# A change to a kernel

A Trainium2 kernel in raw Bass. Each change is traced through the code before it is run; then its result is given, and at the end why.

## The inputs

From the reference program:

~~~python
D_MODEL = 1024
BATCH = 1
SEQ = 512
DEPTH = 2
N_META = 16
D_MIX = D_MODEL
LRU_WIDTH = D_MIX // 2
LRU_HEADS = 8
LRU_HEAD_DIM = LRU_WIDTH // LRU_HEADS
CONV_WIDTH = 4
LRU_C = 8.0
MLA_HEADS = 8
QK_NOPE = 64
QK_ROPE = 32
V_DIM = (D_MIX - LRU_WIDTH) // MLA_HEADS
Q_LORA = 3 * D_MODEL // 8
KV_LORA = D_MODEL // 4
IN_COLS = 2 * LRU_WIDTH + Q_LORA + KV_LORA + QK_ROPE
D_FF = 11 * D_MODEL // 4
ROPE_THETA = 10000.0
Q_BLOCK = 128
EPS = 1e-6
kernel_name = 'hymba_rglru_mla_macaron_sandwich'
~~~

The reference program's inputs, by name, type and shape:

~~~text
x: float32 [1, 512, 1024]
meta_tokens: float32 [16, 1024]
ffn1_pre_g: float32 [2, 1024]
ffn1_w_gate: float32 [2, 1024, 2816]
ffn1_w_up: float32 [2, 1024, 2816]
ffn1_w_down: float32 [2, 2816, 1024]
ffn1_post_g: float32 [2, 1024]
mix_pre_g: float32 [2, 1024]
w_in: float32 [2, 1024, 1696]
lru_conv_w: float32 [2, 4, 512]
lru_conv_b: float32 [2, 512]
lru_w_a: float32 [2, 8, 64, 64]
lru_b_a: float32 [2, 512]
lru_w_x: float32 [2, 8, 64, 64]
lru_b_x: float32 [2, 512]
lru_lambda: float32 [2, 512]
mla_q_norm_g: float32 [2, 384]
mla_w_uq: float32 [2, 384, 768]
mla_kv_norm_g: float32 [2, 256]
mla_w_ukv: float32 [2, 256, 1024]
lru_out_g: float32 [2, 512]
mla_out_g: float32 [2, 512]
w_out: float32 [2, 1024, 1024]
mix_post_g: float32 [2, 1024]
ffn2_pre_g: float32 [2, 1024]
ffn2_w_gate: float32 [2, 1024, 2816]
ffn2_w_up: float32 [2, 1024, 2816]
ffn2_w_down: float32 [2, 2816, 1024]
ffn2_post_g: float32 [2, 1024]
~~~

## The kernel

This version passes the check below. Parts that the changes do not touch are left out, as marked.

~~~python
from contextlib import ExitStack
import numpy as np
import concourse.bass as bass
from concourse import mybir
F32 = mybir.dt.float32
F32R = mybir.dt.float32r
BF16 = mybir.dt.bfloat16
ALU = mybir.AluOpType
ACT = mybir.ActivationFunctionType
AX = mybir.AxisListType
P = 128
EPS = 1e-6
LRU_C = 8.0
N_META = 16
SEQ = 512
T = N_META + SEQ
# ... lines 17 to 20 left out
W = 512
WC = W // P
HEADS = 8
NOPE = 64
ROPE = 32
VD = 64
QL = 384
QC = QL // P
KVL = 256
KVC = KVL // P
ROPE_THETA = 10000.0
RING = 4
MASKED = -1e30
PARAMS = [
    ("ffn1_pre_g", DC), ("ffn1_post_g", DC), ("mix_pre_g", DC), ("mix_post_g", DC),
    ("ffn2_pre_g", DC), ("ffn2_post_g", DC), ("lru_conv_w", CONV * WC), ("lru_conv_b", WC),
    ("lru_b_a", WC), ("lru_b_x", WC), ("lru_lambda", WC), ("mla_q_norm_g", QC),
    ("mla_kv_norm_g", KVC), ("lru_out_g", WC), ("mla_out_g", WC),
]
PCOL = {}
NPAR = 0
# ... lines 42 to 51 stand in the diff
STAT_AFTER = {2: 2, 3: 7}
ACT_ORDER = {
    0: {(0, 0): [("hi", 0)], (0, 3): [("hi", 1)], (0, 8): [("hi", 2)], (1, 1): [("hi", 3)],
        (1, 4): [("pre", 0)]},
    2: {(0, 3): [("out", 6), ("hi", 0)], (0, 6): [("hi", 1)], (0, 8): [("out", 7), ("hi", 2)],
        (1, 2): [("hi", 3)], (1, 4): [("pre", 0)]},
    3: {(-1, 6): [("hi", 0)], (0, 0): [("out", 5)], (0, 3): [("out", 6)], (0, 4): [("hi", 1)],
        (0, 7): [("out", 7)], (0, 8): [("hi", 2)], (1, 1): [("hi", 3)], (1, 3): [("pre", 0)]},
# ... lines 60 to 63 left out
def build_program(nc, a, out, depth, d_ff):
    FC = d_ff // P
    FH = FC // 2
    MAXT = max(FH, DC)
# ... lines 68 to 70 left out
    slot0 = []
# ... lines 72 to 77 left out
    U = {}
# ... lines 79 to 102 left out
    def trimmed(b):
        return b >= NB - 2
    def unit_q(b, hd):
        return U[b, "q"] + hd
    def pair_of(u):
        return PAIR_OF[u]
    def free_for(u):
        return NTH[u] + 1
# ... lines 111 to 116 stand in the diff
        last = DC - 1 - lead
        per = [last + 1 - lead + (k - lead) for k in split]
        first = DC - split[b]
        if m < first:
# ... lines 121 to 126 left out
    def out_slot(b, m):
        return slot0[b] + (S_OUT + m if b % 3 == 1 else 2 * FC + 2 * m + 1)
# ... lines 129 to 134 left out
    with ExitStack() as ctx:
        def sem(name):
            return ctx.enter_context(nc.semaphore(name))
# ... lines 138 to 147 left out
        CH = T * 4
# ... lines 149 to 155 left out
        whi = sb("whi", [P, RING, MAXT * P], F32R)
        wlo = sb("wlo", [P, RING, MAXT * P], F32R)
# ... lines 158 to 161 left out
        consts = sb("consts", [P, NCONST], F32)
# ... lines 163 to 182 left out
        ylh = over("ylh", [P, WC, T], F32R, xr_at)
        gr_at = off[0]
        gr = over("gr", [P, WC, T], F32)
        xc = over("xc", [P, WC, T], F32)
# ... lines 187 to 189 left out
        vt = over("vt", [P, 5, HEADS * VD], F32, xch_at)
# ... lines 191 to 203 left out
        ckvh = over("ckvh", [P, KVC, T], F32R)
        ckvl = over("ckvl", [P, KVC, T], F32R)
        assert 4 * HEADS * VD * 4 + HEADS * VD * 4 <= 2 * QC * CH
        prob = [over(f"prob{i}", [P, T], F32, z_at + c * CH) for i, c in enumerate((0, 1, 3))]
        probT = [over(f"probT{i}", [P, 5 * P], F32, z_at + 4 * CH + i * 5 * P * 4) for i in range(3)]
        prob.append(over("prob3", [P, T], F32, z_at + 4 * CH + 3 * 5 * P * 4))
        assert 5 * CH + 3 * 5 * P * 4 <= (QC + 3 * KVC) * CH
        ropet = [over("ropet0", [P, T], F32, z_at + 2 * CH), over("ropet1", [P, T], F32)]
        kt_of = [sb_at(f"kt{i}", at, [P, 4, T], F32) for i, at in enumerate((xh_at, xl_at))]
        qt_of = [sb_at(f"qt{i}", at + 4 * CH, [P, 4, T], F32) for i, at in enumerate((xh_at, xl_at))]
        f_mix = [sb_at(f"f_mix{i}", at, [P, WC, T], F32) for i, at in enumerate((gr_at, ig_at))]
# ... lines 215 to 223 left out
        def pair(i):
            return ps[:, i * 1024:(i + 1) * 1024]
        ident = consts[:, C_ID:C_ID + P]
        ones = consts[:, C_ONE:C_ONE + P]
# ... lines 228 to 233 stand in the diff
        def toks(t2, trim):
            return t2[:, N_META:T] if trim else t2[:, 0:T]
        def span(trim, s):
            return (N_META + s * (SEQ // 2), SEQ // 2) if trim else (s * HALF, HALF)
        def half(t2, trim, s):
            t0, nt = span(trim, s)
            return t2[:, t0:t0 + nt]
# ... lines 241 to 248 left out
        def bank(u, trim, s):
            c0 = pair_of(u) * 1024 + s * 512
            return ps[:, c0:c0 + span(trim, s)[1]]
# ... lines 252 to 264 left out
        raw_full = [sem(f"raw_full{i}") for i in range(RING)]
        hi_ready = sem("hi_ready")
        lo_ready = sem("lo_ready")
        slots_used = sem("slots_used")
        psum_free = [sem(f"psum_free{i}") for i in range(4)]
        act_chain = sem("act_chain")
        dve_chain = sem("dve_chain")
# ... lines 272 to 308 left out
        gelu_ready = sem("gelu_ready")
# ... lines 310 to 312 left out
        rs_lru = sem("rs_lru")
        yn_ready = sem("yn_ready")
        ylh_ready = sem("ylh_ready")
# ... lines 316 to 318 left out
        v_mm = sem("v_mm")
# ... lines 320 to 322 left out
        s0_max = sem("s0_max")
        s0_exp = sem("s0_exp")
        t0_mm = sem("t0_mm")
# ... lines 326 to 329 left out
        prob_ready = sem("prob_ready")
# ... lines 331 to 350 left out
        NQ = 4
# ... lines 352 to 358 left out
        def place(e):
            hd, i = e // NQ, e % NQ
            return 2 * 1024 if i == NQ - 1 else (3 * hd + i) % 4 * 512
        def before(e):
            hd, i = e // NQ, e % NQ
            if i == NQ - 1:
                return e - NQ if hd else None
            n = 3 * hd + i - 4
            return n // 3 * NQ + n % 3 if n >= 0 else None
        def score_cols(e):
            c0, nk = place(e), keys_of(e % NQ + 1)
            if e % NQ < NQ - 1:
                return ps[:, c0:c0 + nk]
            return ps[:, c0:c0 + 1024].rearrange("p (a b) -> p a b", a=2)[:, :, 0:HALF]
        def turned_cols(e):
            return ps[:, place(e):place(e) + (e % NQ + 2) * P]
        def meta_turned(c, n):
            return ps[0:N_META, 3 * 512 + c:3 * 512 + c + n]
        def block_of(j):
            return (0, N_META) if j == 0 else (N_META + (j - 1) * P, P)
        def n_meta_layers(l):
            return l
        block = ctx.enter_context(nc.Block())
# ... lines 382 to 388 stand in the diff
                l, s0 = b // 3, slot0[b]
                if b % 3 == 1:
                    for n in range(S_OUT):
                        if n < S_GATE:
                            src = a["w_in"][l, n]
                        elif n == S_GATE:
                            src = a["w_gates"][l]
                        elif n < S_K:
                            src = a["w_in"][l, n - 1]
                        elif n == S_K:
                            src = a["w_k"][l]
                        elif n < S_V:
                            src = a["w_q"][l, n - S_Q]
                        else:
# ... lines 403 to 408 stand in the diff
                            sp.dma_start(ropet[0][:, :], a["rope"][0]).then_inc(rope0_in, 16)
                    with sp.Fori(0, DC // 4) as j:
                        for m in range(4):
                            load(s0 + S_OUT + m, a["w_out"][l, j * 4 + m], j * 4)
                else:
                    name = "ffn1" if b % 3 == 0 else "ffn2"
                    with sp.Fori(0, FC // 2) as j:
# ... lines 416 to 418 left out
                    with sp.Fori(0, DC // 2) as j:
# ... lines 420 to 422 left out
            for s in range(2):
                for k in range(DC):
                    sp.wait_ge(h_ready, seam_n(NB - 1, s, k))
                    sp.dma_start(out[k][:, s * (SEQ // 2):(s + 1) * (SEQ // 2)], half(h[:, k, :], True, s))\
                        .then_inc(out_done, 16)
            sp.wait_ge(out_done, 16 * 2 * DC)
        @block.gpsimd
        def _(pool):
            def lo(n, adv=0):
                pool.wait_ge(hi_ready, n + 1 + adv)
# ... lines 433 to 437 left out
                ins.then_inc(lo_ready, 1)
# ... lines 439 to 466 left out
            for b in range(NB):
                seam(b)
                lo_run(slot0[b] + RING, slot0[b + 1] if b + 1 < NB else NSLOT)
        @block.scalar
        def _(act):
            chain = Chain(act, act_chain)
            act.dma_start(par[:, :, :], a["params"]).then_inc(par_in, 16)
            for i, (s, k0, nk) in enumerate(H_PARTS):
# ... lines 475 to 477 left out
                if i == 0:
                    act.dma_start(consts[:, :], a["consts"]).then_inc(consts_in, 16)
            def tables(i):
                act.add_instruction(mybir.InstLoadActFuncSet(name=nc.get_next_instruction_name(),
                                                             act_func_set_id=i, ins=[], outs=[]))
# ... lines 483 to 488 stand in the diff
                nc.scalar.activation(halves(dst, trim), unit(u, trim), ACT.Ln, scale=1.0 / n,
                                     bias=eps).then_inc(psum_free[pair_of(u)], 1)
                act.wait_ge(psum_free[pair_of(u)], read_out(u))
                return nc.scalar.activation(toks(dst, trim), toks(dst, trim), ACT.Exp, scale=-0.5, bias=bias)
            def rms_ln_half(dst, u, n, trim, s):
                return nc.scalar.activation(half(dst, trim, s), bank(u, trim, s), ACT.Ln, scale=1.0 / n,
                                            bias=eps)
            def operand_half(b, k, s):
                l, trim = b // 3, b > 0 and trimmed(b - 1)
                g = ("ffn1_pre_g", "mix_pre_g", "ffn2_pre_g")[b % 3]
                if b == 0:
                    for i, (hs, k0, _) in enumerate(H_PARTS):
# ... lines 501 to 504 left out
                nc.scalar.activation(half(xh[:, k, :], trim, s), half(h[:, k, :], trim, s), ACT.Copy,
                                     scale=col(g, l, k)).then_inc(xh_ready, 1)
# ... lines 507 to 511 left out
            def rs_pre_half(b, s):
# ... lines 513 to 517 left out
                else:
                    ln.then_inc(psum_free[pair_of(u)], 1)
                    act.wait_ge(psum_free[pair_of(u)], read_out(u))
# ... lines 521 to 524 left out
            def output_chunk(b, m):
                trim, u = trimmed(b), U[b, "out"] + m
                act.wait_ge(slots_used, slot_used(out_slot(b, m)))
# ... lines 528 to 531 left out
                nc.scalar.activation(halves(f(b, m), trim), unit(u, trim), ACT.Copy,
                                     scale=post_gain(b, m)).then_inc(psum_free[pair_of(u)], 1)
            def output_half(b, m, s):
# ... lines 535 to 537 left out
                else:
                    act.wait_ge(slots_used, slot_used(out_slot(b, m)))
# ... lines 540 to 542 left out
                ins = nc.scalar.activation(half(f(b, m), trim, s), bank(u, trim, s), ACT.Copy,
                                           scale=post_gain(b, m))
                if s == 1:
                    ins.then_inc(psum_free[pair_of(u)], 1)
# ... lines 547 to 579 left out
            nc.scalar.activation(small[:, 0:depth * WC], small[:, 0:depth * WC], ACT.Exp,
                                 scale=-1.0).then_inc(setup_exp, 1)
            def ffn(b):
                s0, f0 = slot0[b], (b // 3 * 2 + b % 3 // 2) * FC
                u0, trim = U[b, "gu"], b > 0 and trimmed(b - 1)
                def hidden(m, it=0):
                    adv = it * RING
                    ug = u0 + 2 * m
                    mm = m + 2 * it
                    act.wait_ge(psum_free[pair_of(ug)], read_out(ug) + it)
                    nc.scalar.activation(toks(tmp[2], trim), toks(tmp[0], trim), ACT.Silu).then_inc(silu_ready, 1)
                    hi(s0 + 2 * m + RING, adv)
                    act.wait_ge(hid_ready, f0 + mm + 1)
                    nc.scalar.activation(toks(hidh[:, mm, :], trim), toks(tmp[3], trim),
                                         ACT.Copy).then_inc(hidh_ready, 1)
# ... lines 595 to 607 left out
            def mixer(b):
# ... lines 609 to 611 left out
                for c in range(WC):
                    act.wait_ge(xc_ready, WC * l + c + 1)
                    nc.scalar.activation(xch[:, c, :], xc[:, c, :], ACT.Copy).then_inc(xch_ready, 1)
# ... lines 615 to 617 left out
                for g, dst in enumerate((rg, ig)):
                    for c in range(WC):
# ... lines 620 to 622 left out
                        else:
                            act.wait_ge(slots_used, slot_used(s0 + S_GATE))
                        nc.scalar.activation(halves(dst[:, c, :], False), unit(u, False), ACT.Tanh,
                                             scale=0.5, bias=half_b[:, l, g, c:c + 1])\
                            .then_inc(psum_free[pair_of(u)], 1)
                    hi(s0 + 10 + g)
                for c in range(QC):
                    u = U[b, "cq"] + c
                    act.wait_ge(psum_free[pair_of(u)], read_out(u))
                    nc.scalar.activation(cqh[:, c, :], cq[:, c, :], ACT.Copy,
                                         scale=col("mla_q_norm_g", l, c)).then_inc(cqh_ready, 1)
                for c in range(WC):
                    u = U[b, "gate"] + c
                    A, nA = decay[:, 0, l, c:c + 1], decay[:, 1, l, c:c + 1]
                    act.wait_ge(psum_free[pair_of(u)], read_out(u))
# ... lines 638 to 641 left out
                hi(s0 + 12)
                hi(s0 + 13)
# ... lines 644 to 646 left out
                hi(s0 + 14)
                act.wait_ge(stat_mix, 3 * l + 2)
                inv_rms(tmp[3], U[b, "statkv"], KVL).then_inc(rs_kv, 1)
                for c in range(KVC):
                    act.wait_ge(ckvn_ready, KVC * l + c + 1)
                    nc.scalar.activation(ckvh[:, c, :], ckv[:, c, :], ACT.Copy,
                                         scale=col("mla_kv_norm_g", l, c)).then_inc(ckvh_ready, 1)
                hi(s0 + 15)
                for c in range(WC):
                    act.wait_ge(lru_c, WC * l + c + 1)
                    nc.scalar.activation(rg[:, c, :], rg[:, c, :], ACT.Sqrt, scale=0.25)\
                        .then_inc(lru_root, 1)
                for n in (16, 17, 18):
                    hi(s0 + n)
                act.wait_ge(sel_mm, l + 1)
# ... lines 662 to 672 stand in the diff
                        act.wait_ge(k_mm, (HEADS // 2 - 1) * l + i + 1)
                    else:
                        act.wait_ge(slots_used, slot_used(s0 + S_K))
                    nc.scalar.activation(halves(kt(2 * i)[0:NOPE], False), unit(u, False)[0:NOPE],
                                         ACT.Copy)
                    nc.scalar.activation(halves(kt(2 * i + 1)[NOPE:P], False), unit(u, False)[NOPE:P],
# ... lines 679 to 709 stand in the diff
                    if e >= 2 and copied_by_act((e - 2) % NQ + 1):
                        transposed_copy_act(l, e - 2)
                    if e < ITEMS:
                        E, i = ITEMS * l + e, e % NQ + 1
                        dst = prob[e % 4][:, 0:keys_of(i)] if i < NQ else halves(prob[e % 4], False)
# ... lines 715 to 727 stand in the diff
                        nc.scalar.activation(tmp[i][:, 0:EARLY * VD], osb[:, i, 0:EARLY * VD], ACT.Square,
                                             accum_out=small[:, 24 + i:25 + i]).then_inc(osq_ready, 1)
                        n_sq += 1
                    if i == 0 and not trimmed(b):
                        act.wait_ge(t0_copied, 2 * (n_meta_layers(l) + 1))
                        nc.scalar.activation(rs_in[0:N_META, 0:W], osb0[0:N_META, :], ACT.Square,
                                             accum_out=small[0:N_META, 28:29]).then_inc(osq_ready, 1)
                        n_sq += 1
                        act.wait_ge(osq_ready, n_sq)
                        chain.link(nc.scalar.activation(small[0:N_META, 36:37], small[0:N_META, 28:29],
                                                        ACT.Ln, scale=1.0 / W, bias=eps[0:N_META]))
                        nc.scalar.activation(small[0:N_META, 36:37], small[0:N_META, 36:37],
                                             ACT.Exp, scale=-0.5).then_inc(rs_att0, 1)
                act.wait_ge(o_copied, HEADS * (l + 1))
                for i in range(NQ):
                    nc.scalar.activation(tmp[i][:, EARLY * VD:W], osb[:, i, EARLY * VD:W], ACT.Square,
                                         accum_out=small[:, 60 + i:61 + i]).then_inc(osq_ready, 1)
                act.wait_ge(osum_ready, l + 1)
                chain.link(nc.scalar.activation(small[:, 32:36], small[:, 24:28], ACT.Ln,
                                                scale=1.0 / W, bias=eps))
                nc.scalar.activation(small[:, 32:36], small[:, 32:36], ACT.Exp, scale=-0.5)\
                    .then_inc(rs_att, 1)
                for c in range(WC):
                    act.wait_ge(tr_mm, WC * l + c + 1)
                    pr, g = pair(pair_of(U[b, "tr"] + c)), col("mla_out_g", l, c)
                    if not trimmed(b):
                        nc.scalar.activation(xh[:, WC + c, 0:N_META], pr[:, 512:512 + N_META], ACT.Copy,
                                             scale=g)
# ... lines 756 to 761 left out
            def transposed_copy_act(l, e):
# ... lines 763 to 766 left out
                nc.scalar.activation(probT[e % 3][:, 0:(i + 1) * P], turned_cols(e), ACT.Copy).then_inc(t_act, 1)
# ... lines 768 to 775 left out
        def _(dve):
# ... lines 777 to 858 left out
            def ffn(b):
                s0, f0 = slot0[b], (b // 3 * 2 + b % 3 // 2) * FC
                u0, trim = U[b, "gu"], b > 0 and trimmed(b - 1)
                def hidden(m, it=0):
                    adv, mm = it * RING, m + 2 * it
                    ug, uu = u0 + 2 * m, u0 + 2 * m + 1
                    dve.wait_ge(slots_used, slot_used(s0 + 2 * m) + adv)
                    nc.vector.tensor_tensor(halves(tmp[0], trim), unit(ug, trim), halves(rs_in, trim),
                                            ALU.mult).then_inc(psum_free[pair_of(ug)], 1)
                    dve.wait_ge(slots_used, slot_used(s0 + 2 * m + 1) + adv)
                    nc.vector.tensor_tensor(halves(tmp[1], trim), unit(uu, trim), halves(rs_in, trim),
                                            ALU.mult).then_inc(psum_free[pair_of(uu)], 1)
                    dve.wait_ge(psum_free[pair_of(uu)], read_out(uu) + it)
                    dve.wait_ge(silu_ready, f0 + mm + 1)
                    nc.vector.tensor_tensor(toks(tmp[3], trim), toks(tmp[2], trim), toks(tmp[1], trim),
                                            ALU.mult).then_inc(hid_ready, 1)
                    dve.wait_ge(hidh_ready, f0 + mm + 1)
# ... lines 876 to 887 left out
            def scaled(dst, u, n):
                dve.wait_ge(slots_used, slot_used(n))
                nc.vector.tensor_tensor(halves(dst, False), unit(u, False), halves(rs_in, False),
                                        ALU.mult).then_inc(psum_free[pair_of(u)], 1)
                dve.wait_ge(psum_free[pair_of(u)], read_out(u))
            def mixer(b):
                l, s0 = b // 3, slot0[b]
                dve.wait_ge(rs_pre, 2 * (b + 1))
                dve.wait_ge(slots_used, slot_used(s0))
# ... lines 897 to 923 left out
                def rope_key():
# ... lines 925 to 927 left out
                    dve.wait_ge(slots_used, slot_used(s0 + S_KR))
                    nc.vector.tensor_tensor(halves(tmp[4][0:kr2], False), unit(u, False)[0:kr2],
                                            halves(tmp[4][0:kr2], False), ALU.mult)\
                        .then_inc(psum_free[pair_of(u)], 1)
# ... lines 932 to 945 left out
                for c in range(KVC):
                    dve.wait_ge(ckvh_ready, KVC * l + c + 1)
# ... lines 948 to 962 left out
                def queries(hd):
                    u = unit_q(b, hd)
                    if hd % 2 == 0:
                        dve.wait_ge(q_mm, HEADS // 2 * l + hd // 2 + 1)
                    else:
                        dve.wait_ge(slots_used, slot_used(s0 + S_Q + hd // 2))
                    nc.vector.tensor_tensor(halves(qt(hd), False), unit(u, False),
                                            halves(ropet[hd % 2], False), ALU.mult)\
                        .then_inc(psum_free[pair_of(u)], 1)
                u = U[b, "sel"]
                dve.wait_ge(psum_free[pair_of(u)], read_out(u))
                for i, (p0, p1) in enumerate(((NOPE, P), (0, NOPE))):
                    nc.vector.tensor_copy(kt_of[i][p0:p1, :, :],
                                          tmp[0][p0:p1, :].unsqueeze(1).broadcast_to([NOPE, 4, T]))\
# ... lines 977 to 979 left out
                for c in range(WC):
                    dve.wait_ge(gelu_ready, WC * l + c + 1)
                    nc.vector.tensor_tensor(xc[:, c, :], xc[:, c, :], gr[:, c, :], ALU.mult)\
# ... lines 983 to 988 left out
                    if c > 1:
                        dve.wait_ge(lsum_ready, 3 * l + c - 1)
                    nc.vector.tensor_tensor(ig[:, 0, :], ig[:, 0, :], ig[:, c, :], ALU.add)\
                        .then_inc(lsum_ready, 1)
# ... lines 993 to 1000 stand in the diff
                    dve.wait_ge(ylh_ready, WC * l + c + 1)
# ... lines 1002 to 1012 stand in the diff
                    nc.vector.tensor_reduce(mx, s0p, AX.X, ALU.max).then_inc(s0_max, 1)
                    dve.wait_ge(s0_max, 2 * m0 + 1)
                    nc.vector.tensor_tensor(p0, s0p, mx.unsqueeze(2).broadcast_to([nm, HEADS, nm]),
                                            ALU.subtract).then_inc(s0_max, 1)
                def meta_copy():
                    dve.wait_ge(s0_exp, m0 + 1)
                    chain.link(nc.vector.tensor_reduce(dn, p0, AX.X, ALU.add))
                    dve.wait_ge(t0_mm, m0 + 1)
                    nc.vector.tensor_copy(probT[2][0:nm, 0:P], meta_turned(0, P)).then_inc(t0_copied, 1)
                    chain.link(nc.vector.reciprocal(dn, dn))
                def meta_outputs():
                    dve.wait_ge(o0_mm, m0 + 1)
                    nc.vector.tensor_tensor(
                        osb0[0:nm, :].rearrange("p (h d) -> p h d", h=HEADS),
                        ps[0:nm, 7 * 512:8 * 512].rearrange("p (h d) -> p h d", h=HEADS),
                        dn.unsqueeze(2).broadcast_to([nm, HEADS, VD]), ALU.mult).then_inc(t0_copied, 1)
                def head_out(hd):
                    H = HEADS * l + hd
                    rd = small[:, 56:60]
                    dve.wait_ge(pv_mm, ITEMS * l + NQ * (hd + 1))
                    chain.link(nc.vector.reciprocal(rd, small[:, 16 + NQ * (hd % 2):20 + NQ * (hd % 2)]))
                    nc.vector.tensor_tensor(
# ... lines 1035 to 1042 stand in the diff
                    q = e - 2
                    if 0 <= q < ITEMS and not copied_by_act(q % NQ + 1):
                        Q, i = ITEMS * l + q, q % NQ + 1
                        dve.wait_ge(t_mm, Q + 1)
                        if q >= 3:
                            dve.wait_ge(pv_mm, Q - 2)
                        nc.vector.tensor_copy(probT[q % 3][:, 0:(i + 1) * P], turned_cols(q))\
                            .then_inc(t_dve, 1)
                    if e < ITEMS:
                        E, i = ITEMS * l + e, e % NQ + 1
                        dve.wait_ge(s_mm, E + 1)
                        if e >= 4:
                            dve.wait_ge(prob_ready, E - 3)
# ... lines 1056 to 1065 stand in the diff
                    dve.wait_ge(rs_att0, n_meta_layers(l) + 1)
                    nc.vector.tensor_scalar(osb0[0:N_META, :], osb0[0:N_META, :], small[0:N_META, 36:37],
                                            None, ALU.mult).then_inc(on_ready, 1)
                dve.wait_ge(osq_ready, OSQ * (l + 1) + n_meta_layers(l) + (0 if trimmed(b) else 1))
                nc.vector.tensor_tensor(small[:, 24:28], small[:, 24:28], small[:, 60:64], ALU.add)\
                    .then_inc(osum_ready, 1)
                dve.wait_ge(rs_att, l + 1)
                for c in range(WC):
                    o = osb[:, :, c * P:(c + 1) * P]
                    nc.vector.tensor_tensor(o, o, small[:, 32:36].unsqueeze(2).broadcast_to([P, NQ, P]),
                                            ALU.mult).then_inc(on_ready, 1)
                for c in range(WC):
                    dve.wait_ge(yah_ready, WC * l + c + 1)
                    u = U[b, "tr"] + c
                    pr, g = pair(pair_of(u)), col("mla_out_g", l, c)
                    if not trimmed(b):
                        nc.vector.scalar_tensor_tensor(xl[:, WC + c, 0:N_META], pr[:, 512:512 + N_META], g,
                                                       xh[:, WC + c, 0:N_META].bitcast(F32), ALU.mult,
                                                       ALU.subtract)
                    nc.vector.scalar_tensor_tensor(xl[:, WC + c, N_META:T], pr[:, 0:SEQ], g,
                                                   xh[:, WC + c, N_META:T].bitcast(F32), ALU.mult,
                                                   ALU.subtract).then_inc(psum_free[pair_of(u)], 1)
# ... lines 1088 to 1103 left out
                if b % 3 == 1:
                    mixer(b)
                else:
                    ffn(b)
            seam(NB)
# ... lines 1109 to 1114 stand in the diff
            with pe.Fori(0, WARM_UP // 8):
                for _ in range(8):
                    nc.tensor.matmul(pair(3)[:, 0:P], maskb[:, :], maskb[:, :], start=True, stop=True)
            def mm(o, w, x, start, stop):
                return nc.tensor.matmul(o, w, x, start=start, stop=stop)
            def tile(u, n, t, xhk, xlk, grp, first, last):
                pr, r = pair(pair_of(u)), n % RING
                wh, wl = whi[:, r, t * P:(t + 1) * P], wlo[:, r, t * P:(t + 1) * P]
                for w, x, start, stop in ((wh, xhk, first, False), (wh, xlk, False, False),
                                          (wl, xhk, False, last)):
                    for t0, nt, c0 in grp:
# ... lines 1126 to 1132 stand in the diff
                slot_in(n, adv)
                if not led:
                    unit_free(u, it)
                for k in range(DC):
                    if leads and k == DC - 1:
                        unit_free(u + 1, it)
                    ins = tile(u, n, k, xh[:, k, :], xl[:, k, :], groups(trim), k == 0, k == DC - 1)
                ins.then_inc(slots_used, 1)
            def opening(b, u, n, trim):
                first, second = groups(trim)
                for q in range(3):
                    slot_in(n + q)
                    unit_free(u + q)
# ... lines 1146 to 1156 left out
                for q in range(3):
# ... lines 1158 to 1163 left out
                    ins.then_inc(slots_used, 1)
            def output(b, x, first=0):
                trim, Q = trimmed(b), 1 if b % 3 == 1 else 2
                per = len(x) // Q
                def chunk(m, grp, taking, giving):
# ... lines 1169 to 1171 left out
                    for k in range(len(x)):
# ... lines 1173 to 1180 left out
                        if giving and t == per - 1:
                            ins.then_inc(slots_used, 1)
# ... lines 1183 to 1224 left out
            def mixer(b):
# ... lines 1226 to 1236 left out
                for g in range(2 * WC):
# ... lines 1238 to 1242 left out
                    ins.then_inc(gate_mm if g < 2 * WC - 1 else slots_used, 1)
# ... lines 1244 to 1255 left out
                pe.wait_ge(psum_free[pair_of(ukr)], read_out(ukr))
# ... lines 1257 to 1261 left out
                slot_in(n)
                pe.wait_ge(ckvl_ready, KVC * (l + 1))
                for i in range(HEADS // 2):
                    u = U[b, "k"] + i
                    unit_free(u)
                    for c in range(KVC):
                        ins = tile(u, n, KVC * i + c, ckvh[:, c, :], ckvl[:, c, :], grp, c == 0, c == KVC - 1)
                    ins.then_inc(k_mm if i < HEADS // 2 - 1 else slots_used, 1)
                pe.wait_ge(cql_ready, QC * (l + 1))
                for hd in range(HEADS):
                    u, n = unit_q(b, hd), s0 + S_Q + hd // 2
                    if hd % 2 == 0:
                        slot_in(n)
                    unit_free(u)
                    for c in range(QC):
                        ins = tile(u, n, QC * (hd % 2) + c, cqh[:, c, :], cql[:, c, :], grp,
                                   c == 0, c == QC - 1)
# ... lines 1279 to 1299 stand in the diff
                def turn_back(c):
                    u = ot + c
                    if c < 2:
                        pe.wait_ge(o_copied, HEADS * (l + 1))
                    unit_free(u)
                    pe.wait_ge(on_ready, n_on + c + 1)
                    pr = pair(pair_of(u))
                    if not trimmed(b):
                        nc.tensor.transpose(pr[:, 512:512 + N_META], osb0[0:N_META, c * P:(c + 1) * P],
                                            ident[0:N_META, 0:N_META])
                    for i in range(NQ):
                        ins = nc.tensor.transpose(pr[:, i * P:(i + 1) * P], osb[:, i, c * P:(c + 1) * P], ident)
                    ins.then_inc(tr_mm, 1)
                x = [(ylh[:, k, :], yll[:, k, :]) for k in range(WC)] + \
                    [(xh[:, k, :], xl[:, k, :]) for k in range(WC, DC)]
                def out_part(m, k0, k1):
                    u, n = U[b, "out"] + m, out_slot(b, m)
                    if k0 == 0:
                        slot_in(n)
                        unit_free(u)
                    for k in range(k0, k1):
                        if m == 0 and k >= WC:
                            tr = ot + k - WC
                            pe.wait_ge(psum_free[pair_of(tr)], read_out(tr))
                        ins = tile(u, n, k, x[k][0], x[k][1], groups(trimmed(b)), k == 0, k == DC - 1)
                    if k1 == DC:
                        ins.then_inc(slots_used, 1)
# ... lines 1327 to 1330 left out
                turn_back(1)
                out_part(1, 2, WC)
                turn_back(2)
                turn_back(3)
# ... lines 1335 to 1348 stand in the diff
                    for hd in range(HEADS):
                        o = meta_turned(hd * nm, nm)
                        mm(o, qt(hd)[:, 0:nm], kt(hd)[:, 0:nm], True, False)
                        ins = mm(o, identb[0:nm, 0:nm], maskb[0:nm, 0:nm], False, True)
                    ins.then_inc(s0_mm, 1)
# ... lines 1354 to 1360 stand in the diff
                    pe.wait_ge(t0_copied, 2 * m0 + 1)
                    for hd in range(HEADS):
                        ins = mm(ps[0:nm, 7 * 512 + hd * VD:7 * 512 + (hd + 1) * VD],
                                 probT[2][0:nm, hd * nm:(hd + 1) * nm],
                                 vt[0:nm, 0, hd * VD:(hd + 1) * VD], True, True)
                    ins.then_inc(o0_mm, 1)
                def scores(e):
                    E, hd, i = ITEMS * l + e, e // NQ, e % NQ + 1
                    t0, nk, c = block_of(i)[0], keys_of(i), place(e)
                    if before(e) is not None:
                        copied(before(e))
                    elif e == NQ and not trimmed(b):
                        pe.wait_ge(t0_copied, 2 * m0 + 1)
                    parts = [(0, nk, c)] if i < NQ else [(0, HALF, c), (HALF, HALF, c + 512)]
                    for k0, n, c0 in parts:
                        tail = k0 + n == nk
                        mm(ps[:, c0:c0 + n], qt(hd)[:, t0:t0 + P], kt(hd)[:, k0:k0 + n], True, not tail)
                        if tail:
                            ins = mm(ps[:, c0 + n - P:c0 + n], identb[:, :], maskb[:, :], False, True)
                    ins.then_inc(s_mm, 1)
                def copied(e):
                    full, i = ITEMS // 2 * l + e // NQ * 2, e % NQ + 1
# ... lines 1383 to 1386 left out
                def transposes(e):
                    E, i = ITEMS * l + e, e % NQ + 1
                    pe.wait_ge(prob_ready, E + 1)
                    for j in range(i + 1):
                        k0, c0 = block_of(j)[0], place(e) + j * P
                        ins = nc.tensor.transpose(ps[:, c0:c0 + P], prob[e % 4][:, k0:k0 + P], ident)
                    ins.then_inc(t_mm, 1)
                def outputs(e):
                    hd, i = e // NQ, e % NQ + 1
                    copied(e)
                    if i == 1 and hd >= 2:
                        pe.wait_ge(o_copied, HEADS * l + hd - 1)
                    if e == NQ and not trimmed(b):
# ... lines 1400 to 1419 stand in the diff
                    if e == 3 and not trimmed(b):
                        meta_outputs()
                    if e >= 3:
                        outputs(e - 3)
# ... lines 1424 to 1444 left out
def _consts():
    c = np.zeros((P, NCONST), np.float32)
    c[:, C_ID:C_ID + P] = np.eye(P)
    c[:, C_ONE:C_ONE + P] = 1.0
    for i in range(ROPE):
        for q in range(P // ROPE):
            c[i, C_SEL + q * ROPE + i] = 1.0
# ... lines 1452 to 1457 stand in the diff
    inv = (1.0 / (np.float32(ROPE_THETA) ** (np.arange(0, ROPE, 2, dtype=np.float32) / np.float32(ROPE))))
    ang = np.arange(T, dtype=np.float32)[None, :] * inv.astype(np.float32)[:, None]
    cos, sin = np.cos(ang), np.sin(ang)
    factors = np.concatenate([cos, cos, -sin, sin], axis=0)
    one = np.ones((NOPE, T))
    return np.stack([np.concatenate([one, factors]), np.concatenate([factors, one])]).astype(np.float32)
def kernel(**inputs):
# ... lines 1465 to 1469 left out
    arrays = {"consts": _consts(), "rope": _rope()}
# ... lines 1471 to 1507 left out
~~~

## The check

Each version is built for the chip and then run in the instruction-level simulator with its race detector on. The run must end, and the outputs must be finite and agree with the reference within bounds. A version can fail by a data race, a semaphore race, a deadlock, NaN or inf, wrong values, a read of memory that it has not written, or a refusal by the build. The simulator fills memory that was never written with NaN and refuses most reads of bytes that still belong to an earlier tile. The race detector takes semaphore waits and drains, with what follows from them, as order. Queue order serves between TensorE's matmuls and transposes, except in the row-tile case below; on another engine it does not order a compute instruction's write after an earlier compute instruction's read, whatever the distance. It also counts as data races, when nothing orders them, two engines on one PSUM bank and 32-partition quadrant, reads included; two matmuls from different row tiles of one tiling mode into one bank and quadrant; and two Pool instructions in which different Q7 cores both read or both write the same 16 partitions, the cores being counted from each operand's start partition. A wait on an engine's compute instruction covers its earlier compute instructions. Most reads of SBUF or PSUM bytes last written under another tensor's name are refused, padding included.

## Change 1, to the kernel above

~~~diff
--- before.py
+++ after.py
@@ -42,10 +42,12 @@
 for _name, _n in PARAMS:
     PCOL[_name] = NPAR
     NPAR += _n
-C_ID, C_ONE, C_SEL, C_MASK, C_EPS, C_LNS, NCONST = 0, P, 2 * P, 3 * P, 4 * P, 4 * P + 1, 4 * P + 2
+C_ID, C_ONE, C_SEL, C_MASK, C_EPS, C_LNS, C_META, NCONST = (
+    0, P, 2 * P, 3 * P, 4 * P, 4 * P + 1, 4 * P + 2, 4 * P + 3)
 S_XR, S_CQ, S_GATE, S_CKV, S_KR, S_GR, S_K, S_Q, S_V, S_OUT = 0, 4, 7, 8, 10, 11, 15, 16, 20, 21
 MIX_TILES = [DC] * 7 + [2 * WC] + [DC] * 7 + [4 * KVC] + [2 * QC] * 4 + [KVC * 4] + [DC] * DC
 V_UNITS = ((0,), (1, 2), (3, 4))
+LRU_AT = (4, 6, 8)
 EXP_TANH_TABLES, LN_EXP_TABLES, SILU_TABLES = 0, 6, 18
 WARM_UP = 72
 LO_PARTS = 4
@@ -111,6 +113,8 @@
     def read_out(u):
         return NTH[u] + 2
     def slot_used(n):
+        return n + 1 + RING
+    def lo_made(n):
         return n + 1 + RING
     split = [3 if b % 3 == 1 else 2 for b in range(NB)]
     def events(b, m, s, lead):
@@ -228,6 +232,7 @@
         sel = consts[:, C_SEL:C_SEL + P]
         eps = consts[:, C_EPS:C_EPS + 1]
         ln_scale = consts[:, C_LNS:C_LNS + 1]
+        is_meta = consts[:, C_META:C_META + 1]
         def col(name, l, k, p=P):
             c = PCOL[name] + k
             return par[0:p, l, c:c + 1]
@@ -382,7 +387,7 @@
         @block.sync
         def _(sp):
             def load(n, src, adv=0):
-                sp.wait_ge(slots_used, n + 1 + adv)
+                sp.wait_ge(lo_ready, n + 1 + adv)
                 k = tiles[n] * P
                 sp.dma_start(raw[:, n % RING, 0:k], src).then_inc(raw_full[n % RING], 16)
             for b in range(NB):
@@ -403,6 +408,7 @@
                             src = a["w_v"][l]
                         load(s0 + n, src)
                         if n == RING:
+                            sp.wait_ge(slots_used, slot_used(s0 - 1))
                             sp.dma_start(ropet[1][:, :], a["rope"][1]).then_inc(rope1_in, 16)
                         if n == S_K:
                             sp.wait_ge(cql_ready, QC * (l + 1))
@@ -483,6 +489,8 @@
             def hi(n, adv=0):
                 if n < NSLOT:
                     r, k = n % RING, tiles[n] * P
+                    if n >= RING:
+                        act.wait_ge(slots_used, slot_used(n - RING) + adv)
                     act.wait_ge(raw_full[r], 16 * (n // RING + 1) + adv * 4)
                     nc.scalar.activation(whi[:, r, 0:k], raw[:, r, 0:k], ACT.Copy).then_inc(hi_ready, 1)
             def inv_rms(dst, u, n, trim=False, bias=0.0):
@@ -662,11 +670,6 @@
                 u = U[b, "sel"]
                 nc.scalar.activation(halves(tmp[0], False), unit(u, False), ACT.Copy)\
                     .then_inc(psum_free[pair_of(u)], 1)
-                for c in range(WC):
-                    u = U[b, "gr"] + c
-                    act.wait_ge(psum_free[pair_of(u)], read_out(u))
-                    nc.scalar.activation(gr[:, c, :], gr[:, c, :], ACT.Gelu_apprx_tanh)\
-                        .then_inc(gelu_ready, 1)
                 for i in range(HEADS // 2):
                     u = U[b, "k"] + i
                     if i < HEADS // 2 - 1:
@@ -679,31 +682,36 @@
                                          ACT.Copy).then_inc(psum_free[pair_of(u)], 1)
                 hi(s0 + 19)
                 for c in range(WC):
+                    u = U[b, "gr"] + c
+                    act.wait_ge(psum_free[pair_of(u)], read_out(u))
+                    nc.scalar.activation(gr[:, c, :], gr[:, c, :], ACT.Gelu_apprx_tanh)\
+                        .then_inc(gelu_ready, 1)
+                for c in range(WC):
                     act.wait_ge(y_ready, WC * l + c + 1)
                     nc.scalar.activation(ig[:, c, :], xc[:, c, :], ACT.Square).then_inc(ysq_ready, 1)
                 tables(LN_EXP_TABLES)
-                hi(s0 + 20)
+                for n in (20, 21, 22):
+                    hi(s0 + n)
                 act.wait_ge(stat_mix, 3 * l + 3)
                 inv_rms(tmp[4], U[b, "statl"], W).then_inc(rs_lru, 1)
-                for c in range(WC):
-                    act.wait_ge(yn_ready, WC * l + c + 1)
-                    nc.scalar.activation(ylh[:, c, :], xc[:, c, :], ACT.Copy,
-                                         scale=col("lru_out_g", l, c)).then_inc(ylh_ready, 1)
-                for i, blocks in enumerate(V_UNITS):
-                    u = U[b, "v"] + i
+                def values(i):
+                    u, blocks = U[b, "v"] + i, V_UNITS[i]
                     if i < 2:
                         act.wait_ge(v_mm, 2 * l + i + 1)
                     else:
                         act.wait_ge(slots_used, slot_used(s0 + S_V))
                     nc.scalar.activation(vt[:, blocks[0]:blocks[0] + len(blocks), :],
                                          pair(pair_of(u)).rearrange("p (a b) -> p a b", a=2)[:, 0:len(blocks), :],
-                                         ACT.Copy).then_inc(psum_free[pair_of(u)], 1)
-                for n in (21, 22, 23):
-                    hi(s0 + n)
-                if not trimmed(b):
-                    m0 = n_meta_layers(l)
-                    act.wait_ge(s0_max, 2 * m0 + 2)
-                    nc.scalar.activation(prob[3][0:N_META, 0:P], prob[3][0:N_META, 0:P], ACT.Exp)\
+                                         ACT.Copy, scale=is_meta if i == 0 else 1.0).then_inc(psum_free[pair_of(u)], 1)
+                def lru_hi(c):
+                    act.wait_ge(yn_ready, WC * l + c + 1)
+                    nc.scalar.activation(ylh[:, c, :], xc[:, c, :], ACT.Copy,
+                                         scale=col("lru_out_g", l, c)).then_inc(ylh_ready, 1)
+                hi(s0 + 23)
+                values(0)
+                def meta_exp():
+                    act.wait_ge(s0_max, 2 * n_meta_layers(l) + 2)
+                    nc.scalar.activation(prob[2][0:N_META, 0:P], prob[2][0:N_META, 0:P], ACT.Exp)\
                         .then_inc(s0_exp, 1)
                 n_sq = OSQ * l + n_meta_layers(l)
                 for e in range(ITEMS + 2):
@@ -715,13 +723,20 @@
                         act.wait_ge(max_ready, E + 1)
                         if e >= 4:
                             act.wait_ge(t_mm, E - 3)
-                        elif e == 3 and not trimmed(b):
+                        elif e == 2 and not trimmed(b):
                             act.wait_ge(t0_mm, n_meta_layers(l) + 1)
                         nc.scalar.activation(dst, score_cols(e), ACT.Exp, bias=small[:, 8 + e % 4:9 + e % 4],
                                              accum_out=small[:, 16 + e % 8:17 + e % 8])\
                             .then_inc(prob_ready, 1)
+                    if e == 1:
+                        values(1)
+                        if not trimmed(b):
+                            meta_exp()
+                        values(2)
                     if e == 3:
                         hi(s0 + 24)
+                    if 0 <= e - LRU_AT[1] < WC:
+                        lru_hi(e - LRU_AT[1])
                     i = e - (ITEMS - NQ)
                     if 0 <= i < NQ:
                         act.wait_ge(o_copied, HEADS * l + EARLY)
@@ -993,8 +1008,8 @@
                 queries(5)
                 queries(6)
                 queries(7)
-                dve.wait_ge(rs_lru, l + 1)
-                for c in range(WC):
+                def lru_norm(c):
+                    dve.wait_ge(rs_lru, l + 1)
                     nc.vector.tensor_tensor(xc[:, c, :], xc[:, c, :], tmp[4][:, :], ALU.mult)\
                         .then_inc(yn_ready, 1)
                 def lru_lo(c):
@@ -1002,11 +1017,9 @@
                     nc.vector.scalar_tensor_tensor(yll[:, c, :], xc[:, c, :], col("lru_out_g", l, c),
                                                    ylh[:, c, :].bitcast(F32), ALU.mult,
                                                    ALU.subtract).then_inc(yll_ready, 1)
-                for c in range(WC - 1):
-                    lru_lo(c)
                 m0, nm = n_meta_layers(l), N_META
                 mx, dn = small[0:nm, 40:48], small[0:nm, 48:56]
-                p0 = prob[3][0:nm, 0:P].rearrange("p (h k) -> p h k", h=HEADS)
+                p0 = prob[2][0:nm, 0:P].rearrange("p (h k) -> p h k", h=HEADS)
                 def meta_maxima():
                     s0p = meta_turned(0, P).rearrange("p (h k) -> p h k", h=HEADS)
                     dve.wait_ge(s0_mm, m0 + 1)
@@ -1035,8 +1048,6 @@
                         osb[:, :, hd * VD:(hd + 1) * VD],
                         pair(3)[:, (hd % 2) * 512:(hd % 2) * 512 + NQ * VD].rearrange("p (i d) -> p i d", i=NQ),
                         rd.unsqueeze(2).broadcast_to([P, NQ, VD]), ALU.mult).then_inc(o_copied, 1)
-                if not trimmed(b):
-                    meta_maxima()
                 for e in range(ITEMS + 3):
                     if e == 4 and not trimmed(b):
                         meta_outputs()
@@ -1056,10 +1067,14 @@
                         nc.vector.tensor_reduce(small[:, 8 + e % 4:9 + e % 4], score_cols(e),
                                                 AX.X if i < NQ else AX.XY, ALU.max,
                                                 negate=True).then_inc(max_ready, 1)
+                    if e == 1 and not trimmed(b):
+                        meta_maxima()
                     if e == 2 and not trimmed(b):
                         meta_copy()
-                    if e == 5:
-                        lru_lo(WC - 1)
+                    if 0 <= e - LRU_AT[0] < WC:
+                        lru_norm(e - LRU_AT[0])
+                    if 0 <= e - LRU_AT[2] < WC:
+                        lru_lo(e - LRU_AT[2])
                     if e >= 3 and (e - 3) % NQ == NQ - 1:
                         head_out((e - 3) // NQ)
                 if not trimmed(b):
@@ -1109,6 +1124,7 @@
         @block.tensor
         def _(pe):
             pe.sem_inc(slots_used, RING)
+            pe.sem_inc(lo_ready, RING)
             for i in range(4):
                 pe.sem_inc(psum_free[i], 1)
             pe.wait_ge(zeros_ready, 1)
@@ -1126,7 +1142,7 @@
                         ins = mm(pr[:, c0:c0 + nt], w, x[:, t0:t0 + nt], start, stop)
                 return ins
             def slot_in(n, adv=0):
-                pe.wait_ge(lo_ready, n + 1 + adv)
+                pe.wait_ge(lo_ready, lo_made(n) + adv)
             def unit_free(u, it=0):
                 pe.wait_ge(psum_free[pair_of(u)], free_for(u) + it)
             def product(u, n, trim, adv=0, it=0, led=False, leads=False):
@@ -1279,21 +1295,7 @@
                     ins.then_inc(slots_used if hd % 2 else q_mm, 1)
                 pe.wait_ge(lsum_ready, 3 * (l + 1))
                 partition_sum(U[b, "statl"], False, [ig[:, 0, :]], stat_mix)
-                n = s0 + S_V
-                slot_in(n)
-                r = n % RING
-                for i, blocks in enumerate(V_UNITS):
-                    u = U[b, "v"] + i
-                    unit_free(u)
-                    for q, block in enumerate(blocks):
-                        t0 = block_of(block)[0]
-                        o = pair(pair_of(u))[:, q * 512:(q + 1) * 512]
-                        for c in range(KVC):
-                            wv = slice(c * W, (c + 1) * W)
-                            mm(o, ckvh[:, c, t0:t0 + P], whi[:, r, wv], c == 0, False)
-                            mm(o, ckvh[:, c, t0:t0 + P], wlo[:, r, wv], False, False)
-                            ins = mm(o, ckvl[:, c, t0:t0 + P], whi[:, r, wv], False, c == KVC - 1)
-                    ins.then_inc(v_mm if i < 2 else slots_used, 1)
+                values(b, 0)
                 attention(b)
                 ot = U[b, "tr"]
                 n_on = WC * l + n_meta_layers(l) + (0 if trimmed(b) else 1)
@@ -1335,14 +1337,27 @@
                 out_part(0, WC, DC)
                 out_part(1, WC, DC)
                 output(b, x, 2)
+            def values(b, i):
+                n, u = slot0[b] + S_V, U[b, "v"] + i
+                slot_in(n)
+                r = n % RING
+                unit_free(u)
+                for q, block in enumerate(V_UNITS[i]):
+                    t0 = block_of(block)[0]
+                    o = pair(pair_of(u))[:, q * 512:(q + 1) * 512]
+                    for c in range(KVC):
+                        wv = slice(c * W, (c + 1) * W)
+                        mm(o, ckvh[:, c, t0:t0 + P], whi[:, r, wv], c == 0, False)
+                        mm(o, ckvh[:, c, t0:t0 + P], wlo[:, r, wv], False, False)
+                        ins = mm(o, ckvl[:, c, t0:t0 + P], whi[:, r, wv], False, c == KVC - 1)
+                ins.then_inc(v_mm if i < 2 else slots_used, 1)
             def attention(b):
                 l = b // 3
                 def read(u):
                     pe.wait_ge(psum_free[pair_of(u)], read_out(u))
-                for hd in range(HEADS // 2, HEADS):
-                    read(unit_q(b, hd))
+                for i in range(HEADS // 2):
+                    read(U[b, "k"] + i)
                 read(U[b, "statl"])
-                read(U[b, "v"])
                 pe.wait_ge(krope_ready, 2 * (l + 1))
                 m0, nm = n_meta_layers(l), N_META
                 def meta_scores():
@@ -1354,7 +1369,7 @@
                 def meta_transposes():
                     pe.wait_ge(s0_exp, m0 + 1)
                     for hd in range(HEADS):
-                        ins = mm(meta_turned(hd * nm, nm), prob[3][0:nm, hd * nm:(hd + 1) * nm],
+                        ins = mm(meta_turned(hd * nm, nm), prob[2][0:nm, hd * nm:(hd + 1) * nm],
                                  ident[0:nm, 0:nm], True, True)
                     ins.then_inc(t0_mm, 1)
                 def meta_outputs():
@@ -1400,20 +1415,27 @@
                         pe.wait_ge(t0_copied, 2 * m0 + 2)
                     c0 = (hd % 2) * 512 + (i - 1) * VD
                     for j in range(i + 1):
-                        kn = block_of(j)[1]
-                        ins = mm(pair(3)[:, c0:c0 + VD], probT[e % 3][0:kn, j * P:(j + 1) * P],
-                                 vt[0:kn, j, hd * VD:(hd + 1) * VD], j == 0, j == i)
+                        ins = mm(pair(3)[:, c0:c0 + VD], probT[e % 3][:, j * P:(j + 1) * P],
+                                 vt[:, j, hd * VD:(hd + 1) * VD], j == 0, j == i)
                     ins.then_inc(pv_mm, 1)
-                if not trimmed(b):
-                    meta_scores()
                 for e in range(ITEMS + 3):
-                    if e == 2 and not trimmed(b):
-                        meta_transposes()
+                    if e == 2:
+                        values(b, 1)
+                        read(U[b, "v"])
+                        if not trimmed(b):
+                            for hd in range(HEADS):
+                                read(unit_q(b, hd))
+                            meta_scores()
+                        values(b, 2)
+                        if not trimmed(b):
+                            meta_transposes()
                     if 2 <= e < ITEMS + 2:
                         transposes(e - 2)
                     if e == NQ - 1:
                         read(U[b, "v"] + 1)
                     if e < ITEMS:
+                        if e % NQ == 0:
+                            read(unit_q(b, e // NQ))
                         scores(e)
                     if e == NQ - 1:
                         read(U[b, "v"] + 2)
@@ -1452,6 +1474,7 @@
             c[ROPE + i, C_SEL + q * ROPE + i] = 1.0
     c[:, C_MASK:C_MASK + P] = np.triu(np.full((P, P), MASKED), 1)
     c[:, C_EPS] = EPS
+    c[0:N_META, C_META] = 1.0
     c[:, C_LNS] = -0.5 * np.log(NOPE + ROPE)
     return c
 def _rope():
~~~

### Trace

1. The diff, in order:
   - Constants: C_META is one new consts column, with `LRU_AT = (4, 6, 8)` and `lo_made`. `slot_used` keeps its value.
   - `is_meta` is a [P,1] view of consts.
   - SP `load` waits on `lo_ready` instead of `slots_used`, and the ropet[1] load gets its own `slots_used` wait.
   - ACT `hi` gains a `slots_used` wait.
   - ACT gelus move behind the kt copies. `hi` 21 to 23 move up. The value copies are split as `values(i)`, with scale `is_meta` on unit 0.
   - ylh goes to e = 6..9. The meta exp moves from prob[3] to prob[2], at e = 1. The `t0_mm` guard moves from e == 3 to e == 2.
   - DVE: yn goes to e = 4..7 and yll to e = 8..11. `p0` is on prob[2], and `meta_maxima` sits at e == 1.
   - PE: `lo_ready` starts at RING and `slot_in` is shifted. Value units 1 and 2, the meta scores and the meta transposes stand at e == 2. The reads on psum_free are rearranged. `outputs` uses 128 rows for block 0.
   - `_consts` fills the new column.

2. Weight ring. `load(n)` waits `lo_ready >= n+1`. The PE adds 4, so n = 4 needs 5, one real lo, that of tile 0. Does this cover the ACT read of raw slot 0? `lo(0)` waits `hi_ready >= 1`, so hi(0) is done too. Load 0 needs 1, which only the PE increment of 4 can supply, since every Pool increment depends on a load. `slot_in(0)` waits 5, one real lo. Both counts agree.

3. Removing `slots_used` from `load` takes away the order between whi slot reuse and the PE. The line `act.wait_ge(slots_used, slot_used(n - RING) + adv)` gives n+1: for n = 4 it is 5, tile 0 used. Pool's wlo write follows hi_ready, so it inherits this. In the loop, hidden calls `hi(s0 + 2*m + RING, adv)`, so n >= 4 always and the guard is never skipped with adv > 0. The old load had the same threshold, so no new cycle arises. Closed.

4. ropet[1] load: `slots_used >= s0 + 4` means tile s0-1 is used, so the preceding block's matmuls have ended. The placement of the overlaid bytes is partly in left-out lines, so nothing is concluded from it.

5. Block 0 with 128 rows. `vt[:, blocks[0]:...]` for unit 0 writes all 128 partitions of block 0, scaled by 1 on rows 0 to 15 and by 0 on the rest. A transpose with j = 0 takes `prob[..][:, 0:P]`, and keys_of(1) is at least 128 columns, so `probT[:, 0:P]` is written on all partitions. The added products are finite times zero. The [P,1] scale is a legal ACT operand. Values hold.

6. PSUM at e = 0..3. Scores 0 and 1 use banks 0 and 1, score 2 uses bank 2, score 3 uses banks 4 and 5. The kept reads of v+1 before score 3 and of v+2 before the first pair(3) output fit v, v+1 and v+2 in pairs 1, 2 and 3. `read(U[b,"v"])` now stands before the meta scores in bank 3 and before score 2. `read(statl)` stands before score 0. The q units are read by `read(unit_q(b, e // NQ))` or, for meta, all eight. These waits cover the banks, given that pairing; the table itself is left out.

7. Could e = 1..2 deadlock? PE e = 2: values 1, meta scores, values 2, then it waits `s0_exp`. ACT at e = 1 waits max_ready 2, then `v_mm`, then `s0_max`. DVE at e = 1 has given max 2 and then runs `meta_maxima` after `s0_mm`. PE gave scores 0 and 1 before. ACT then gives s0_exp, and values(2) waits for a matmul group already issued. No cycle. hi(24) at e == 3 needs tile s0+20 used, which is value unit 2, already finished. Closed.

8. The LRU pieces: DVE e = 4..7 gives yn, ACT e = 6..9 waits for yn c+1, DVE e = 8..11 waits for ylh c+1. ACT at e = 6 needs only max_ready of item 6, and DVE has passed yn 0 by then. DVE at e = 8 needs s_mm of item 8 and prob_ready of item 4, neither of which waits for yll. Closed.

9. Meta probabilities in prob[2]. Writers and readers: DVE subtract writes `p0`, ACT exps it, PE transposes it, and DVE reads it again in `meta_copy`: `chain.link(nc.vector.tensor_reduce(dn, p0, AX.X, ALU.add))`. The next writer is the ACT exp for e = 2, with `dst = prob[e % 4][:, 0:keys_of(i)]`, prob[2] on all partitions, covering rows 0 to 15 and columns 0 to 127.

10. Which wait puts that write after the DVE read? ACT at e = 2 waits `max_ready >= E + 1`, 3 for layer 0, and `t0_mm >= 1`. In DVE's loop at e = 2 the item-2 maximum with `.then_inc(max_ready, 1)` stands before `if e == 2 ...: meta_copy()`. So max_ready 3 covers only instructions ahead of the `dn` reduction. `t0_mm` is raised by the PE after `s0_exp`; the PE does not wait for `dn`. Any copy of item 0 by ACT depends on PE transposes, again not on `dn`.

11. Does an older arrangement show the missing edge? With prob[3] the overwrite came at e = 3, waiting max_ready 4, issued after `meta_copy` on DVE, so that wait covered the reduction. Moving to prob[2] brings the overwrite one item earlier while `meta_copy` stays at e == 2. `t0_copied`, which follows the reduction, is waited for by PE `meta_outputs` at e == 3, and not by this ACT exp. The engines are independent processors, as the Trainium skill's big-picture page says, so only a semaphore would order them.

12. Is the path taken? b = 1 is untrimmed, since trimmed blocks are b >= 4 of six. ACT write and DVE read of the same SBUF bytes are unordered in layer 0. If the write won, `dn` would also be wrong, but the detector reports the missing order in any case.

13. Forecast: the ring, PSUM reads and zeroed block 0 hold on the printed lines, and no cycle was found. The fault certain to be met is the unordered prob[2] pair, DVE's `dn` reduction against ACT's item-2 exp, a data race on SBUF.

Verdict before the run: it fails with a data race (chance of passing: 4 in 100).

### Result

The version failed with a data race.

~~~text
RaceCondition: Single-core race (core 0)
WRITE(prob2_93) without proper synchronization with prior op READ(prob2_93) which is DVE instruction #288, but this WRITE is only synchronized with DVE instructions through #287.
Prior Instruction I-4054 : DVE TensorReduce wait:S[s0_exp]>=1 out=[dt.float32@small_69_set+48:[[64, 16], [1, 8]]] in=[dt.float32@prob2_93_set:[[528, 16], [16, 8], [1, 16]]] op=AluOpType.add axis=AxisListType.X  update:S[dve_chain]++1
Current Instruction I-2042 : ACT Activation wait:S[t0_mm]>=1 out=[dt.float32@prob2_93_set:[[528, 128], [1, 400]], dt.float32@small_69_set+18:[[64, 128], [1, 1]]] in=[dt.float32@ps_set+1024:[[4096, 128], [1, 400]], dt.float32@small_69_set+10:[[64, 128], [1, 1]], 1, 0] func=ActivationFunctionType.Exp  update:S[prob_ready]++1
  F
~~~

## Trying a fix

Step 10 found this fault: DVE #288 is the `dn` TensorReduce on `prob2_93`, and the item-2 Activation is synchronized only through #287. The reduction must precede the maximum that raises `max_ready` to 3; moving `meta_copy` there adds no semaphore and keeps prob[2].

~~~diff
--- before.py
+++ after.py
@@ -1050,4 +1050,6 @@
                         rd.unsqueeze(2).broadcast_to([P, NQ, VD]), ALU.mult).then_inc(o_copied, 1)
                 for e in range(ITEMS + 3):
+                    if e == 2 and not trimmed(b):
+                        meta_copy()
                     if e == 4 and not trimmed(b):
                         meta_outputs()
@@ -1070,6 +1072,4 @@
                     if e == 1 and not trimmed(b):
                         meta_maxima()
-                    if e == 2 and not trimmed(b):
-                        meta_copy()
                     if 0 <= e - LRU_AT[0] < WC:
                         lru_norm(e - LRU_AT[0])
~~~

ACT's existing wait for `max_ready` 3 now covers the reduction. `meta_copy` waits for `s0_exp` and `t0_mm`; the PE gives the latter before `scores(2)`, and ACT gives the former at e = 1, so no cycle arises. The probT[2] write still follows all value matmuls through `t0_mm`. Counts stay unchanged. The remaining risk is a second fault in left-out overlays, such as the later xc and yll accesses or the ropet[1] load. Chance of passing: 84 in 100.

The patched version passed the check.

The run confirms that the new place of `meta_copy()` orders the pair and brings no deadlock; no chip ran it. It cures the fault and keeps prob[2]. It gives up having item 2's maximum issued ahead of the meta sum and copy. "The reduction must precede the maximum" is too strong: an ACT wait for `t0_copied` at `2 * m0 + 1` before item 2's exponential would also follow the sum. No overlay fault showed.

## Why change 1 failed

The deciding rule is the checker's, shown by the message: a wait covers an engine's instructions only through the one that raised the count. Before the change the overwrite of the meta probabilities waited for an increment that DVE raised after `meta_copy()`.

A chip is exposed too: the big-picture page of the Trainium skill has the engines run in parallel, ordered only by semaphores. If the write lands first, `dn` sums other probabilities and the meta rows are scaled wrongly (not run).

The trace in hindsight. Steps 9 to 11 decided it. Step 8 is false in "ACT at e = 6 needs only max_ready of item 6": the code also has `act.wait_ge(t_mm, E - 3)` for e >= 4, which in layer 0 is t_mm 3, item 2's transposes. The pass of the patched version shows that no hang follows from this. That pass also settles for the checker the ring counts, the block 0 rows and the later LRU pieces, which the patch left alone. Step 6 rested on a pairing of units that is left out, and step 4 left its overlay open; the run reported no fault at either.

To carry over. When a temporary moves to a buffer that is reused one item earlier, check that every read of the temporary is ordered, directly or through other waits, before an increment that the overwriter waits for.
